# A change to a kernel

A Trainium2 kernel in raw Bass. Each change is traced through the code before it is run; then its result is given, and at the end why.

## The inputs

From the reference program:

~~~python
D_MODEL = 1024
BATCH = 1
SEQ = 256
DEPTH = 2
H_A = 8
DH_A = 128
D_CQ = 256
ROT_A = DH_A // 4
H_IDX = 8
D_IDX = 64
ROT_IDX = D_IDX // 4
TOPK_MAX = 256
Q_BLOCK = 128
ROPE_THETA = 500000.0
MAX_POS_OFFSET = 1024
N_R = 64
H_R = D_MODEL // N_R
D_R = H_R * N_R
LORA_W = 64
LORA_A = 64
LORA_V = 32
LORA_G = 128
GN_EPS = 64e-5
D_FF = ((8 * D_MODEL // 3 + 127) // 128) * 128
CONV_W = 3
LN_EPS = 1e-5
ATT_SIZES = (D_CQ, DH_A, DH_A, D_IDX, H_IDX)
RWKV_SIZES = (D_R, D_R, D_R, LORA_W, LORA_A, LORA_G)
N_ATT = sum(ATT_SIZES)
N_GATE = 2 * D_MODEL
N_RWKV = sum(RWKV_SIZES)
N_IN0 = N_ATT + N_GATE + N_RWKV
N_IN = N_IN0 + LORA_V
kernel_name = 'hybrid_dsa_rwkv7_deepnorm_trunk'
~~~

The reference program's inputs, by name, type and shape:

~~~text
x: float32 [1, 256, 1024]
positions: int32 [1, 256]
w_in0: float32 [1024, 5960]
w_in_rest: float32 [1, 1024, 5992]
b_gate: float32 [2, 2048]
g_cq: float32 [2, 256]
w_uq: float32 [2, 256, 1024]
w_iq: float32 [2, 256, 512]
g_ik: float32 [2, 64]
b_ik: float32 [2, 64]
w_oa: float32 [2, 1024, 1024]
mu_rwkv: float32 [2, 3328]
mu_vres: float32 [1, 32]
w0: float32 [2, 1024]
w2: float32 [2, 64, 1024]
a0: float32 [2, 1024]
a2: float32 [2, 64, 1024]
v0: float32 [1, 1024]
v2: float32 [1, 32, 1024]
g2: float32 [2, 128, 1024]
k_k: float32 [2, 1024]
k_a: float32 [2, 1024]
r_k: float32 [2, 16, 64]
g_lnx: float32 [2, 1024]
b_lnx: float32 [2, 1024]
w_ob: float32 [2, 1024, 1024]
w_out: float32 [2, 1024, 1024]
ln1_g: float32 [2, 1024]
ln1_b: float32 [2, 1024]
w_up: float32 [2, 1024, 5632]
conv_w: float32 [2, 3, 2816]
conv_b: float32 [2, 2816]
w_down: float32 [2, 2816, 1024]
ln2_g: float32 [2, 1024]
ln2_b: float32 [2, 1024]
~~~

## The kernel

This version passes the check below. Parts that the changes do not touch are left out, as marked.

~~~python
import math
from contextlib import ExitStack
import numpy as np
import concourse.bass as bass
from concourse import mybir
F32 = mybir.dt.float32
F32R = mybir.dt.float32r
I32 = mybir.dt.int32
U32 = mybir.dt.uint32
ALU = mybir.AluOpType
ACT = mybir.ActivationFunctionType
AX = mybir.AxisListType.X
P = 128
D = 1024
T = 256
DEPTH = 2
TT = T // P
KB = D // P
ALPHA = (2 * DEPTH) ** 0.25
H_A, DH_A, D_CQ, ROT_A = 8, 128, 256, 32
# ... lines 21 to 28 left out
N_ATT = D_CQ + 2 * DH_A + D_IDX + H_IDX
N_GATE = 2 * D
# ... lines 31 to 35 left out
CH = 64
NCH = T // CH
GROUPS = 4
GB = KB // GROUPS
NU = GB * NCH
NEG = -1e30
# ... lines 42 to 66 stand in the diff
    s += [("down", i) for i in range(FB)]
    return s
def rkv_slots(g):
    return [("rkv", 8 * t + GB * g + b) for t in range(3) for b in range(GB)]
SLOTS = [(l, *s) for l in range(DEPTH) for s in stream_order(l)]
SLOT_AT = {s: n for n, s in enumerate(SLOTS)}
SPLIT = ("oa", "ob", "out", "up", "down")
SPLITS = [s for s in SLOTS if s[1] in SPLIT]
SPLIT_AT = {s: m for m, s in enumerate(SPLITS)}
NS = 4
# ... lines 77 to 96 left out
    def inc(self, r, name):
        self.next += 1
        assert self.value[r, name] == self.next, (r, name, self.value[r, name], self.next)
        return self.sem, 1
def trunk(nc, x_in, pos_in, stream, lora_in, cpar_in, rpar_in, const_in, masks_in, out):
    ctx = ExitStack()
    with ctx:
        def sb(name, shape, dt=F32):
            return ctx.enter_context(nc.sbuf_tensor(name, shape, dt))
        rounded = {}
# ... lines 107 to 122 left out
        ring = sb("ring", [P, RING, D])
        x_tok = sb("x_tok", [P, TT, D])
        xT = sb_or_parts("xT", [P, KB, T])
        gates = sb_or_parts("gates", [P, 2 * KB, T])
        yb = sb_or_parts("yb", [P, KB, T])
        oT = sb_or_parts("oT", [P, H_A, T])
# ... lines 129 to 155 left out
        rs_ks, vs_dC = sb_or_parts("rs_ks", [P, 2, GB, T]), sb_or_parts("vs_dC", [P, 2, GB, T])
        tha_kkn, X_Y = sb_or_parts("tha_kkn", [P, 2, GB, T]), sb_or_parts("X_Y", [P, 2, NU, CH])
        rs, ks = rs_ks[:, 0, :, :], rs_ks[:, 1, :, :]
        vs_own, dC = vs_dC[:, 0, :, :], vs_dC[:, 1, :, :]
        tha, kkn = tha_kkn[:, 0, :, :], tha_kkn[:, 1, :, :]
        dA, dB, tmp = sb("dA", [P, GB, T]), sb("dB", [P, GB, T]), sb("tmp", [P, GB, T])
        gT = sb("gT", [P, GB, T])
        arc = sb_or_parts("arc", [P, NU, 2, CH])
        qiT = arc[:, :, :, :].rearrange("p (h a) b s -> p h (a b s)", h=4)
        vtmp = scratch[:, 1024:1536]
        a_bd, r_bd = sb_or_parts("a_bd", [P, NU, P]), sb_or_parts("r_bd", [P, NU, P])
        b_bd, k_bd, v_bd = sb_or_parts("b_bd", [P, NU, P]), sb_or_parts("k_bd", [P, NU, P]), sb("v_bd", [P, NU, P])
        W_bd = k_bd
        kt_bd = v_bd
        nT_bd, ak_bd = sb_or_parts("nT_bd", [P, NU, P]), sb_or_parts("ak_bd", [P, NU, P])
        rb_bd, rk_bd = sb_or_parts("rb_bd", [P, NU, P]), sb_or_parts("rk_bd", [P, NU, P])
        bt_bd = sb("bt_bd", [P, NU, P])
        Y_bd, y_bd = sb_or_parts("Y_bd", [P, NU, P]), sb("y_bd", [P, NU, P])
# ... lines 174 to 176 left out
        Zs, Qs, S = sb("Zs", [P, GB, CH]), sb("Qs", [P, GB, CH]), sb("S", [P, 2, GB, CH])
        Sa = sb("Sa", [P, GB, CH])
        pend = sb("pend", [P, 2, GB, NCH])
# ... lines 180 to 184 left out
        lnrow = [bt_bd[:, :, :].rearrange("p u s -> p (u s)"), v_bd[:, :, :].rearrange("p u s -> p (u s)")]
        def words(name):
            t = rounded[name]
            if len(t.shape) == 3:
                return t[:, :, :].rearrange("p a b -> p (a b)")
# ... lines 190 to 208 stand in the diff
        def by_unit(t):
            return t.rearrange("p b (c s) -> p (b c) s", s=CH)
        def vs(r):
            g = r % GROUPS
# ... lines 213 to 226 left out
        landed = [sem(f"slot{i}_landed") for i in range(RING)]
# ... lines 228 to 238 left out
        def pair_slots(n):
            kind, i = n
# ... lines 241 to 246 left out
        for l in L2:
            seen = []
            for s in stream_order(l):
                kind, i = s
# ... lines 251 to 260 left out
        act_dense = Steps(sem("act_dense"), [sum([[n] if n[0] in shifted + ("gate",) else
                                                  [n, (n, "tanh"), (n, "hi")] if n[0] == "up" else []
                                                  for k, n in pairs if k == l], []) for l in L2])
        dve_dense = Steps(sem("dve_dense"), [sum([[n] if n[0] in shifted + ("oa", "ob") else
                                                  [(n, "conv1"), (n, "conv"), (n, "silu"), (n, "whole"), n] if n[0] == "up" else []
                                                  for k, n in pairs if k == l], []) for l in L2])
        def pair_free(l, n):
            return act_dense(l, n) if n[0] == "gate" else dve_dense(l, (n, "whole") if n[0] == "up" else n)
        def by_layer(name, steps):
            return Steps(sem(name), [steps] * DEPTH)
        def by_round(name, steps):
            return Steps(sem(name), [steps] * R)
# ... lines 273 to 279 stand in the diff
        act_x = by_layer("act_x", [f"T{i}" for i in range(4)] + ["Aax"] + [f"U{i}" for i in range(4)] + ["Bax"])
        dve_par = by_layer("dve_par", ["dpar", "lsig"])
        dve_x = by_layer("dve_x", [f"mix{i}" for i in range(4)]
                         + sum([[f"{w}add", f"{w}st", f"{w}mv", f"{w}c", f"{w}n"] for w in "AB"], []))
        act_lora = by_layer("act_lora", ["tanh"])
        pool_x = by_layer("pool_x", ["Aeps", "A", "Beps", "B"])
        pe_att = by_layer("pe_att", ["cqT", "kT", "qiT", "qT"] + [f"s{i}" for i in range(6)]
                          + sum([[f"lg{g}", f"pT{g}", f"o{g}"] for g in range(GROUPS)], []))
        act_att = by_layer("act_att", ["p", "ssq", "cqT", "kT", "qi", "q0", "q1", "qiT", "qT"]
                           + [f"s{i}" for i in range(6)]
                           + sum([[f"e{g}", f"pT{g}", f"o{g}"] for g in range(GROUPS)], []))
# ... lines 291 to 302 left out
        dve_prep = Steps(sem("dve_prep"), [["s", "cum", "cp", "pend", "ss", "rnT"]
                                           + (["v1", "v2", "v"] if r >= GROUPS else [])
                                           + ["kkn", "k2", "kb", "arc", "bneg", "kp", "rkk"] for r in range(R)])
# ... lines 306 to 319 left out
        dve_y = by_round("dve_y", ["m", "m2", "yc", "v8", "yr", "yb1", "yb"])
# ... lines 321 to 324 left out
        def _(sp):
            sp.dma_start(x_tok[:, :, :], x_in.rearrange("(a p) d -> p a d", p=P)).then_inc(inputs_in, 16)
            sp.dma_start(const[:, :], const_in).then_inc(inputs_in, 16)
            for n in range(RING):
                sp.dma_start(ring[:, n, :], stream[n]).then_inc(landed[n], 16)
# ... lines 330 to 332 left out
            def refill(n, k, wait, value):
                sp.wait_ge(wait, value)
                src = stream[n] if isinstance(n, int) else stream[bass.ds(n, 1)].rearrange("a p d -> p (a d)")
                sp.dma_start(ring[:, k, :], src).then_inc(landed[k], 16)
            n = RING
            while n < len(SLOTS):
# ... lines 339 to 342 left out
                wait = dve_split.sem if split else slot_used
                less = n - SPLIT_AT[SLOTS[n - RING]] - 1 if split else RING - 1
                first, last = -(-n // RING), end // RING
                for m in range(n, first * RING):
                    refill(m, m % RING, wait, m - less)
                with sp.Fori(first, last) as i:
                    for k in range(RING):
                        refill(i * RING + k, k, wait, i * RING + (k - less))
                for m in range(last * RING, end):
                    refill(m, m % RING, wait, m - less)
# ... lines 353 to 356 left out
        @block.gpsimd
        def _(pool):
            def zero_bd(l):
# ... lines 360 to 369 stand in the diff
            def small_rows(l):
                if l:
                    pool.wait_ge(*pe_wkv(GROUPS * l - 1, "zg"))
# ... lines 373 to 377 left out
            def norm_rows(l, w):
                i = "AB".index(w)
                if i == 0:
                    pool.wait_ge(*pe_wkv(GROUPS * (l + 1) - 1, f"y{NCH - 1}"))
# ... lines 382 to 401 left out
            for l in L2:
# ... lines 403 to 405 left out
                pool.wait_ge(*act_att(l, "ssq"))
# ... lines 407 to 414 left out
                for g in range(GROUPS):
                    r = GROUPS * l + g
                    pool.wait_ge(*dve_prep(r, "arc"))
                    if r:
                        pool.wait_ge(*pe_wkv(r - 1, f"y{NCH - 1}"))
                    pool.wait_ge(*(pool_y(r - 1, "rstd") if g else pool_prep(r, "rn")))
                    steps = [("abd0", a_bd, 0, 0), ("abd1", a_bd, 0, 1), ("rbd0", r_bd, 1, 0), ("rbd", r_bd, 1, 1)]
                    for name, dst, j, h in steps:
                        pool.tensor_copy(dst[q64(h), :, q64(h)], arc[q64(h), :, j, :]).then_inc(*pool_bd.inc(r, name))
# ... lines 424 to 426 left out
                    pool.wait_ge(*dve_y(r, "v8"))
# ... lines 428 to 437 left out
        def _(pe):
            def slot(l, kind, i):
                n = SLOT_AT[l, kind, i]
                pe.wait_ge(landed[n % RING], 16 * (n // RING + 1))
                return ring[:, n % RING, :]
            def pair_pieces(l, n, rhs):
                d = pair_at[l, n]
                dst = tok(d % 2)
                def piece(b, name, k0):
                    if b == 0 and k0 == 0 and d >= 2:
                        pe.wait_ge(*pair_free(*pairs[d - 2]))
                    w = slot(l, *name)
                    for kb in range(k0, k0 + 4):
                        mm = pe.matmul(dst[:, b, :], w[:, kb * P:kb * P + P], rhs[:, kb, :],
                                       start=(kb == 0), stop=(kb == KB - 1))
                    if k0:
                        mm.then_inc(slot_used, 1)
                return [lambda b=b, name=name, k0=k0: piece(b, name, k0)
                        for b, name in enumerate(pair_slots(n)) for k0 in (0, 4)]
            def pair(l, n, rhs):
                for p in pair_pieces(l, n, rhs):
                    p()
            def slot_parts(l, kind, i):
                m = SPLIT_AT[l, kind, i]
                pe.wait_ge(*dve_split(l, m % per_layer))
                return w_hi[m % NS], w_lo[m % NS]
            def product(dst, left, right, start, stop):
                (lh, ll), (rh, rl) = left, right
                pe.matmul(dst, lh, rh, start=start, stop=False)
                pe.matmul(dst, lh, rl, start=False, stop=False)
                return pe.matmul(dst, ll, rh, start=False, stop=stop)
            def split_pair(l, n, rhs):
                d = pair_at[l, n]
                pe.wait_ge(*pair_free(*pairs[d - 2]))
                for b, name in enumerate(pair_slots(n)):
                    w = slot_parts(l, *name)
                    for kb in range(KB):
                        mm = product(tok(d % 2)[:, b, :], [x[:, kb * P:kb * P + P] for x in w], rhs(kb),
                                     kb == 0, kb == KB - 1)
                    mm.then_inc(slot_used, 1)
            def transposed_x(l, w):
                for i in range(4):
                    if i >= 2:
                        pe.wait_ge(*(act_x(l, f"T{i - 2}") if w == "T" else dve_parts(l, f"x{i - 2}")))
# ... lines 482 to 486 left out
            def prep_1(r):
                l, g = divmod(r, GROUPS)
                if g == 0:
                    pe.wait_ge(*act_lora(l, "tanh"))
                    pe.wait_ge(lora_landed, 32 * (l + 1))
                    pe.wait_ge(*act_att(l, "qT"))
                else:
                    pe.wait_ge(*act_att(l, f"o{g - 1}"))
# ... lines 495 to 677 left out
            for l in L2:
# ... lines 679 to 714 left out
                pe.wait_ge(*act_att(l, "cqT"))
# ... lines 716 to 721 left out
                for j in range(2):
                    w = slot(l, "uq", j)
                    if j:
                        pe.wait_ge(*act_att(l, "kT"))
# ... lines 726 to 742 left out
                for i in range(6):
                    pe.wait_ge(*act_att(l, "qiT" if i < 2 else f"s{i - 2}"))
                    heads, t = (range(4 * i, 4 * i + 4), 0) if i < 2 else (range(2 * (i - 2), 2 * (i - 2) + 2), 1)
                    n = T // 2 * (t + 1)
                    for j, h in enumerate(heads):
                        mm = pe.matmul(bank(2 + i % 2)[:, j * n:j * n + n], qiT[:, h // 2, t * P:t * P + P],
# ... lines 749 to 755 stand in the diff
                        piece()
# ... lines 757 to 774 stand in the diff
                    if g + 1 < GROUPS:
# ... lines 776 to 791 stand in the diff
                    for i in range(n):
                        w = slot_parts(l, kind, i)
                        wait(i)
# ... lines 795 to 799 left out
                token_major("out", KB, lambda i: (mix_hi[i], mix_lo[i]),
                            lambda i: pe.wait_ge(*dve_parts(l, f"mix{i // 2}")))
                pe.wait_ge(*dve_x(l, "An"))
                transposed_x(l, "U")
                pe.wait_ge(*dve_parts(l, "x3"))
                for i in range(FB):
                    split_pair(l, ("up", i), lambda kb: (xT_hi[:, kb, :], xT_lo[:, kb, :]))
                token_major("down", FB, lambda i: (hid_hi[i], hid_lo[i]),
                            lambda i: pe.wait_ge(*dve_dense(l, ("up", i))))
        @block.scalar
        def _(act):
# ... lines 811 to 816 left out
            def rkv(l, g, t):
                r = GROUPS * l + g
                if t == 0 and g:
                    act.wait_ge(*dve_wkv(r - 1, "bv"))
                    act.wait_ge(*dve_prep(r - 1, "rkk"))
                dst = [rs[:, :, :], ks[:, :, :], vs(r)][t]
                shift_scaled(l, ("rkv", 3 * g + t), dst, [8 * t + GB * g + b for b in range(GB)])
            def gate(l, i):
                act.wait_ge(*pair_done(l, ("gate", i)))
                src = tok(pair_at[l, ("gate", i)] % 2)
                for b in range(2):
                    last = act.activation(gates[:, 2 * i + b, :], src[:, b, :], ACT.Tanh, scale=0.5,
                                          bias=dp("hgate", 2 * i + b))
                last.then_inc(*act_dense.inc(l, ("gate", i)))
            def xT_out(l, w):
                for i in range(4):
                    act.wait_ge(*pe_x(l, f"{w}{i}"))
                    dst = xT if w == "T" else xT_hi
                    act.copy(dst[:, 2 * i:2 * i + 2, :], tok(i % 2)).then_inc(*act_x.inc(l, f"{w}{i}"))
            def split_hi(l, m):
                k = l * per_layer + m
                n = SLOT_AT[SPLITS[k]]
                act.wait_ge(landed[n % RING], 16 * (n // RING + 1))
                if m >= NS:
                    act.wait_ge(*used(*SPLITS[k - NS]))
                act.copy(w_hi[k % NS], ring[:, n % RING, :]).then_inc(*act_split.inc(l, m))
            def splits_up_to(l, end):
                for m in range(act_split.next - l * per_layer, min(end, per_layer)):
                    split_hi(l, m)
            def prep_kk(r):
                l, g = divmod(r, GROUPS)
                act.wait_ge(*dve_dense(l, ("rkv", 3 * g + 1)))
# ... lines 849 to 853 left out
            def prep_tanh(r, what, bias, dst, src):
                g = r % GROUPS
                act.wait_ge(*pe_prep(r, {"thw": "zw", "tha": "za", "thv": "zv"}[what]))
                for b in range(GB):
                    last = act.activation(dst[:, b, :], tok(src)[:, b, :], ACT.Tanh, scale=0.5, bias=dp(bias, GB * g + b))
                last.then_inc(*act_prep.inc(r, what))
            def prep_exp(r):
                g = r % GROUPS
                act.wait_ge(*dve_prep(r, "cp"))
                act.activation(flat(dA), flat(dB), ACT.Exp, scale=-DECAY).then_inc(*act_prep.inc(r, "P"))
                act.activation(flat(dC), flat(dC), ACT.Exp, scale=-DECAY).then_inc(*act_prep.inc(r, "Pp"))
                act.activation(flat(dB), flat(dB), ACT.Exp, scale=DECAY).then_inc(*act_prep.inc(r, "iP"))
                act.wait_ge(*pe_prep(r, "ss"))
                act.wait_ge(*act_prep(r, "tha"))
                for b in range(GB):
                    last = act.activation(tmp[:, b, :], tha[:, b, :], ACT.Identity, scale=dp("hka", GB * g + b),
                                          bias=dp("omhka", GB * g + b))
                last.then_inc(*act_prep.inc(r, "kt"))
# ... lines 872 to 878 left out
            def att_exp(l, g):
# ... lines 880 to 884 left out
                last.then_inc(*act_att.inc(l, f"e{g}"))
            def att_pT(l, g):
                act.wait_ge(*pe_att(l, f"pT{g}"))
                act.copy(pT, ps[:, 6:8, 0:384]).then_inc(*act_att.inc(l, f"pT{g}"))
            def att_o(l, g):
                act.wait_ge(*pe_att(l, f"o{g}"))
                act.copy(oT[:, 2 * g:2 * g + 2, :], tok(6)).then_inc(*act_att.inc(l, f"o{g}"))
            def levels(r, lev):
# ... lines 893 to 898 left out
            def z_out(r, c):
                act.wait_ge(*pe_wkv(r, f"Z{c}"))
                act.copy(Zs[:, :, :], bank(2)[:, 0:GB * CH].rearrange("p (b s) -> p b s", s=CH)
                         ).then_inc(*act_wkv.inc(r, f"Z{c}"))
# ... lines 903 to 905 left out
            for l in L2:
                r0 = GROUPS * l
# ... lines 908 to 911 left out
                act.copy(p_tok[:, :, 512:N_ATT], bank(4)[:, 0:T].rearrange("p (t n) -> p t n", t=TT)[:, :, 0:N_ATT - 512]
                         ).then_inc(*act_att.inc(l, "p"))
                act.wait_ge(*act_att(l, "p"))
# ... lines 915 to 917 left out
                last.then_inc(*act_att.inc(l, "ssq"))
                act.wait_ge(*dve_par(l, "dpar"))
                shift_scaled(l, ("lora", 0), lora[:, 0:2, :], [24, 25])
                act.wait_ge(*dve_dense(l, ("lora", 0)))
# ... lines 922 to 929 left out
                last.then_inc(*act_att.inc(l, "cqT"))
# ... lines 931 to 934 left out
                act.copy(kiT[q64(1), 1, :], bank(7)[q64(1), T:2 * T]).then_inc(*act_att.inc(l, "kT"))
# ... lines 936 to 939 left out
                last.then_inc(*act_att.inc(l, "qi"))
                for j in range(2):
# ... lines 942 to 944 left out
                    last.then_inc(*act_att.inc(l, f"q{j}"))
# ... lines 946 to 949 left out
                last.then_inc(*act_att.inc(l, "qiT"))
                act.wait_ge(*pe_att(l, "qT"))
                for i in range(4):
                    last = act.copy(qT[:, 2 * i:2 * i + 2, :], tok(4 + i))
                last.then_inc(*act_att.inc(l, "qT"))
                for i in range(6):
                    act.wait_ge(*pe_att(l, f"s{i}"))
                    if i >= 2:
                        act.wait_ge(*dve_att(l, f"s0{4 * i - 5}" if i < 4 else f"s1{2 * (i - 4) + 1}"))
                    act.activation(rel[:, i % 2, :], bank(2 + i % 2), ACT.Relu).then_inc(*act_att.inc(l, f"s{i}"))
                prep_kk(r0)
# ... lines 961 to 970 stand in the diff
                    nxt = g + 1 < GROUPS
                    if r:
                        act.wait_ge(*pe_wkv(r - 1, f"y{NCH - 1}"))
                    act.copy(Y_bd[:, :, :], ident.unsqueeze(1).broadcast_to([P, NU, P]))
                    act.copy(X_bd, ident.unsqueeze(1).broadcast_to([P, NU, P])).then_inc(*act_wkv.inc(r, "reset"))
                    act.wait_ge(*(dve_prep(r, "v") if l else dve_dense(l, ("rkv", 3 * g + 2))))
                    for h in range(2):
                        last = act.copy(v_bd[q64(h), :, q64(h)], by_unit(vs(r))[q64(h)])
                    last.then_inc(*act_wkv.inc(r, "vbd"))
                    act.wait_ge(*pe_wkv(r, "V"))
                    act.copy(Vc[:, :, :], unit64(7)).then_inc(*act_wkv.inc(r, "Vc"))
                    act.wait_ge(*pe_wkv(r, "tokB"))
                    for k in range(2):
                        last = act.copy(bt_bd[:, 4 * k:4 * k + 4, :], units(4)[:, 4 * k:4 * k + 4, :])
                    last.then_inc(*act_wkv.inc(r, "tokB"))
                    act.wait_ge(*pe_wkv(r, "tokK"))
                    for k in range(2):
                        last = act.copy(kt_bd[:, 4 * k:4 * k + 4, :], units(4)[:, 4 * k:4 * k + 4, :])
                    last.then_inc(*act_wkv.inc(r, "tokK"))
                    if g:
                        y_norm(r - 1)
                    act.wait_ge(*pe_wkv(r, "zg"))
# ... lines 993 to 1047 stand in the diff
                    splits_up_to(l, KB + 2 * i + 2 + NS)
                    act.wait_ge(*dve_x(l, f"mix{i}"))
                    act.copy(rounded["gates"][:, KB + 2 * i:KB + 2 * i + 2, :], gates[:, 2 * i:2 * i + 2, :]
                             ).then_inc(*act_parts.inc(l, f"mix{i}"))
                act.mul(flat(x_tok), flat(x_tok), ALPHA).then_inc(*act_x.inc(l, "Aax"))
                splits_up_to(l, 3 * KB + NS)
                xT_out(l, "U")
                act.mul(flat(x_tok), flat(x_tok), ALPHA).then_inc(*act_x.inc(l, "Bax"))
                for i in range(FB):
                    n = ("up", i)
                    act.wait_ge(*pair_done(l, n))
                    if i >= 2:
                        act.wait_ge(*dve_dense(l, ("up", i - 2)))
# ... lines 1061 to 1064 left out
                    act.wait_ge(*dve_dense(l, (n, "conv")))
                    act.activation(th, c, ACT.Tanh, scale=0.5).then_inc(*act_dense.inc(l, (n, "tanh")))
                    splits_up_to(l, 3 * KB + 2 * i + 2 + NS)
                    act.wait_ge(*dve_dense(l, (n, "whole")))
                    act.copy(hid_hi[i], th).then_inc(*act_dense.inc(l, (n, "hi")))
                splits_up_to(l, per_layer)
        @block.vector
        def _(dve):
            def shift_add(l, n, dst, blocks):
# ... lines 1074 to 1078 left out
                last.then_inc(*dve_dense.inc(l, n))
            def rkv(l, g, t):
                dst = [rs[:, :, :], ks[:, :, :], vs(GROUPS * l + g)][t]
                shift_add(l, ("rkv", 3 * g + t), dst, [8 * t + GB * g + b for b in range(GB)])
            def rotate(l, name, x1, x2, f0, nf, heads, out1=None, out2=None):
                o1, o2 = out1 or x1, out2 or x2
# ... lines 1085 to 1096 left out
            def prep_decay(r):
# ... lines 1098 to 1104 left out
                dve.tensor_tensor(flat(dC), flat(dB), flat(dA), ALU.subtract).then_inc(*dve_prep.inc(r, "cp"))
            def prep_sum(r):
                dve.wait_ge(*act_prep(r, "P"))
                dve.tensor_copy(pend[:, r % 2, :, :], dA[:, :, CH - 1::CH]).then_inc(*dve_prep.inc(r, "pend"))
                dve.wait_ge(*pe_prep(r, "ss"))
                dve.tensor_scalar(ssm[:, :], bank(7)[:, 0:8], 1e-24, None, ALU.max).then_inc(*dve_prep.inc(r, "ss"))
            def prep_rn(r):
                dve.wait_ge(*pe_prep(r, "rnT"))
                dve.tensor_copy(rnT[:, :], bank(7)[0:8, 128:256]).then_inc(*dve_prep.inc(r, "rnT"))
                if r >= GROUPS:
                    g = r % GROUPS
                    dve.wait_ge(*act_prep(r, "thv"))
                    if g:
                        dve.wait_ge(*pe_att(r // GROUPS, f"o{g - 1}"))
                    dve.tensor_tensor(y_bd_free(r), flat2(v_first[:, GB * g:GB * g + GB, :]), flat(vs_own), ALU.subtract
                                      ).then_inc(*dve_prep.inc(r, "v1"))
                    dve.wait_ge(*dve_prep(r, "v1"))
                    dve.scalar_tensor_tensor(out=y_bd_free(r), in0=flat(kkn), scalar=1.0, in1=y_bd_free(r), op0=ALU.add,
                                             op1=ALU.mult).then_inc(*dve_prep.inc(r, "v2"))
                    dve.wait_ge(*dve_prep(r, "v2"))
                    dve.scalar_tensor_tensor(out=flat(vs_own), in0=y_bd_free(r), scalar=0.5, in1=flat(vs_own), op0=ALU.mult,
                                             op1=ALU.add).then_inc(*dve_prep.inc(r, "v"))
# ... lines 1127 to 1130 left out
            def prep_rest(r):
                l, g = divmod(r, GROUPS)
                dve.wait_ge(*pe_prep(r, "rnx"))
                for b in range(GB):
                    last = dve.scalar_tensor_tensor(out=kkn[:, b, :], in0=ks[:, b, :], scalar=cp(l, "k_k", GB * g + b),
                                                    in1=tok(6)[:, b, :], op0=ALU.mult, op1=ALU.mult)
                last.then_inc(*dve_prep.inc(r, "kkn"))
                dve.wait_ge(*act_prep(r, "kt"))
                dve.wait_ge(*dve_prep(r, "kkn"))
                dve.tensor_tensor(flat(ks), flat(ks), flat(tmp), ALU.mult).then_inc(*dve_prep.inc(r, "k2"))
                dve.scalar_tensor_tensor(out=flat(tha), in0=flat(tha), scalar=1.0, in1=flat(kkn), op0=ALU.add, op1=ALU.mult
                                         ).then_inc(*dve_prep.inc(r, "kb"))
                dve.tensor_tensor(arc[:, :, 0, :], by_unit(kkn[:, :, :]), by_unit(dC[:, :, :]), ALU.mult)
                dve.tensor_tensor(arc[:, :, 1, :], by_unit(rs[:, :, :]), by_unit(dA[:, :, :]), ALU.mult
                                  ).then_inc(*dve_prep.inc(r, "arc"))
                if g == 0:
                    dve.wait_ge(zeroed, l + 2)
                dve.wait_ge(*act_prep(r, "iP"))
                dve.wait_ge(*dve_prep(r, "kb"))
                for h in range(2):
                    last = dve.scalar_tensor_tensor(out=b_bd[q64(h), :, q64(h)], in0=by_unit(tha[:, :, :])[q64(h)], scalar=-0.5,
                                                    in1=by_unit(dB[:, :, :])[q64(h)], op0=ALU.mult, op1=ALU.mult)
                last.then_inc(*dve_prep.inc(r, "bneg"))
                for h in range(2):
                    last = dve.tensor_tensor(k_bd[q64(h), :, q64(h)], by_unit(ks[:, :, :])[q64(h)],
                                             by_unit(dB[:, :, :])[q64(h)], ALU.mult)
                last.then_inc(*dve_prep.inc(r, "kp"))
# ... lines 1158 to 1199 left out
            def chunk(r, c):
                two = lambda n: bank(n)[:, 0:GB * CH].rearrange("p (b s) -> p b s", s=CH)
                dve.wait_ge(*pe_wkv(r, f"Q{c}"))
                dve.tensor_copy(Qs[:, :, :], two(3)).then_inc(*dve_wkv.inc(r, f"Q{c}"))
                if c < NCH - 1:
                    src = two(4)
                    dve.wait_ge(*pe_wkv(r, f"S{c}"))
                    if c:
                        dve.tensor_tensor(Sa[:, :, :], src, S[:, (c + 1) % 2, :, :], ALU.add
                                          ).then_inc(*dve_wkv.inc(r, f"S{c}a"))
                        dve.wait_ge(*dve_wkv(r, f"S{c}a"))
                        src = Sa[:, :, :]
                    dve.tensor_tensor(S[:, c % 2, :, :], src, pend[:, r % 2, :, c:c + 1].broadcast_to([P, GB, CH]), ALU.mult
                                      ).then_inc(*dve_wkv.inc(r, f"S{c}"))
            def y_center(r):
                dve.wait_ge(*act_y(r, "y"))
                dve.tensor_reduce(g8[:, 0, :], yt[:, :, :], AX, ALU.add).then_inc(*dve_y.inc(r, "m"))
                dve.wait_ge(*dve_y(r, "m"))
                dve.tensor_scalar(g8[:, 1, :], g8[:, 0, :], -1.0 / N_R, None, ALU.mult).then_inc(*dve_y.inc(r, "m2"))
                dve.wait_ge(*dve_y(r, "m2"))
                dve.tensor_tensor(yt[:, :, :], yt[:, :, :], g8[:, 1, :].unsqueeze(2).broadcast_to([P, NU, CH]), ALU.add
                                  ).then_inc(*dve_y.inc(r, "yc"))
            def y_var(r):
                dve.wait_ge(*act_y(r, "sq"))
                dve.tensor_reduce(g8[:, 2, :], sq[:, :, :], AX, ALU.add).then_inc(*dve_y.inc(r, "v8"))
            def y_scale(r):
                dve.wait_ge(*pool_y(r, "rstd"))
                for h in range(2):
                    last = dve.tensor_tensor(y_bd[q64(h), :, q64(h)], yt[q64(h), :, :],
                                             g8[q64(h), 4, :].unsqueeze(2).broadcast_to([64, NU, CH]), ALU.mult)
                last.then_inc(*dve_y.inc(r, "yr"))
            def y_out(r):
                g = r % GROUPS
                dve.wait_ge(*act_y(r, "yn"))
                dve.tensor_tensor(flat(yt), flat(yt), flat(bv), ALU.add).then_inc(*dve_y.inc(r, "yb1"))
                dve.wait_ge(*dve_y(r, "yb1"))
                dve.tensor_tensor(flat2(yb[:, GB * g:GB * g + GB, :]), flat(yt), flat(gT), ALU.mult
                                  ).then_inc(*dve_y.inc(r, "yb"))
# ... lines 1238 to 1255 left out
            def att_norm(l, g):
                dve.wait_ge(*act_att(l, f"e{g}"))
# ... lines 1258 to 1261 left out
                    last = dve.tensor_scalar(lg[:, a:a + n], lg[:, a:a + n], small[:, 40 + j:41 + j], None, ALU.mult)
                last.then_inc(*dve_att.inc(l, f"pn{g}"))
            def splits_up_to(l, end):
                for m in range(dve_split.next - l * per_layer, min(end, per_layer)):
                    k = l * per_layer + m
                    n = SLOT_AT[SPLITS[k]]
                    dve.wait_ge(*act_split(l, m))
                    dve.tensor_tensor(w_lo[k % NS], ring[:, n % RING, :], f32(w_hi[k % NS]), ALU.subtract
                                      ).then_inc(*dve_split.inc(l, m))
            def mix_rest(l, i):
                dve.wait_ge(*act_parts(l, f"mix{i}"))
                parts = rounded["gates"]
                dve.tensor_tensor(parts[:, 2 * i:2 * i + 2, :], gates[:, 2 * i:2 * i + 2, :],
                                  f32(parts[:, KB + 2 * i:KB + 2 * i + 2, :]), ALU.subtract
                                  ).then_inc(*dve_parts.inc(l, f"mix{i}"))
            def layer_norm(l, w, kind, n):
                s = 0.5 if w == "A" else 1.0
                i = 2 * l + "AB".index(w)
                dve.wait_ge(*used(l, kind, n - 1))
# ... lines 1281 to 1333 left out
            for l in L2:
                r0 = GROUPS * l
# ... lines 1336 to 1435 left out
                for g in range(GROUPS):
                    r = r0 + g
                    nxt = g + 1 < GROUPS
                    grams(r)
                    if g:
                        y_scale(r - 1)
                        y_out(r - 1)
                    bonus(r)
                    if nxt:
                        rkv(l, g + 1, 0)
# ... lines 1446 to 1449 left out
                    if nxt:
                        rkv(l, g + 1, 1)
                    att_norm(l, g)
# ... lines 1453 to 1493 stand in the diff
                    dst = flat2(gates[:, KB + 2 * i:KB + 2 * i + 2, :])
                    dve.scalar_tensor_tensor(out=dst, in0=dst, scalar=1.0, in1=bank(pair_at[l, ("ob", i)] % 2), op0=ALU.add,
                                             op1=ALU.mult).then_inc(*dve_dense.inc(l, ("ob", i)))
                    dve.wait_ge(*dve_dense(l, ("ob", i)))
                    a = flat2(gates[:, 2 * i:2 * i + 2, :])
                    dve.tensor_tensor(a, a, dst, ALU.add).then_inc(*dve_x.inc(l, f"mix{i}"))
# ... lines 1500 to 1502 left out
                splits_up_to(l, 3 * KB + NS)
                layer_norm(l, "A", "out", KB)
                for i in range(4):
                    dve.wait_ge(*act_x(l, f"U{i}"))
                    dve.tensor_tensor(xT_lo[:, 2 * i:2 * i + 2, :], tok(i % 2), f32(xT_hi[:, 2 * i:2 * i + 2, :]), ALU.subtract
                                      ).then_inc(*dve_parts.inc(l, f"x{i}"))
                for i in range(FB):
# ... lines 1510 to 1512 left out
                    for k in (1, 2):
                        dve.wait_ge(*(act_dense(l, n) if k == 1 else dve_dense(l, (n, "conv1"))))
                        dve.scalar_tensor_tensor(out=c[:, k:T], in0=src[:, 0, 0:T - k], scalar=cp(l, "conv_w", (2 - k) * FB + i),
                                                 in1=c[:, k:T], op0=ALU.mult, op1=ALU.add
                                                 ).then_inc(*dve_dense.inc(l, (n, "conv1" if k == 1 else "conv")))
                    splits_up_to(l, 3 * KB + 2 * i + 1 + NS)
                    dve.wait_ge(*act_dense(l, (n, "tanh")))
                    dve.scalar_tensor_tensor(out=c, in0=th, scalar=1.0, in1=c, op0=ALU.add, op1=ALU.mult
                                             ).then_inc(*dve_dense.inc(l, (n, "silu")))
                    dve.wait_ge(*dve_dense(l, (n, "silu")))
                    dve.scalar_tensor_tensor(out=th, in0=c, scalar=0.5, in1=src[:, 1, :], op0=ALU.mult, op1=ALU.mult
                                             ).then_inc(*dve_dense.inc(l, (n, "whole")))
                    splits_up_to(l, 3 * KB + 2 * i + 2 + NS)
                    dve.wait_ge(*act_dense(l, (n, "hi")))
                    dve.tensor_tensor(hid_lo[i], th, f32(hid_hi[i]), ALU.subtract).then_inc(*dve_dense.inc(l, n))
# ... lines 1528 to 1563 left out
def kernel(**inputs):
# ... lines 1565 to 1571 left out
    for l in range(DEPTH):
        w_in = a["w_in0"] if l == 0 else a["w_in_rest"][l - 1]
        rw = w_in[:, N_ATT + N_GATE:N_IN0]
        parts = {"att": _blocks(w_in[:, :N_ATT]), "gate": _blocks(w_in[:, N_ATT:N_ATT + N_GATE]),
# ... lines 1576 to 1598 left out
    for name, v in arrays.items():
        arrays[name] = v = np.ascontiguousarray(v)
        args.append(nc.dram_tensor(name, v.shape, mybir.dt.from_np(v.dtype), kind="ExternalInput").ap())
    args.append(nc.dram_tensor("out_dram", (T, D), F32, kind="ExternalOutput").ap())
# ... lines 1603 to 1605 left out
~~~

## The check

Each version is built for the chip and then run in the instruction-level simulator with its race detector on. The run must end, and the outputs must be finite and agree with the reference within bounds. A version can fail by a data race, a semaphore race, a deadlock, NaN or inf, wrong values, a read of memory that it has not written, or a refusal by the build. The simulator fills memory that was never written with NaN and refuses most reads of bytes that still belong to an earlier tile.

## Change 1, to the kernel above

~~~diff
--- before.py
+++ after.py
@@ -42,25 +42,28 @@
 TAKEN = -3e38
 RING = 4
 GATES_FIRST = 3
-GATES_CHUNKS = [0, 0, 0, 2]
-def gate_pairs(g, where):
-    if where == "first":
-        return list(range(GATES_FIRST))
-    if where == "levels":
-        return list(range(KB - 5, KB - 2)) if g == GROUPS - 1 else []
-    start = GATES_FIRST + sum(GATES_CHUNKS[:g]) if g < GROUPS - 1 else KB - 2
-    return list(range(start, start + GATES_CHUNKS[g]))
+GATES_CHUNKS = [1,1,1,2]
+CHUNK_GAPS = 8
+LEVEL_GAPS = [0, 1, 2, 3, 4, 5, 6, 7]
+def chunk_pairs(g):
+    start = GATES_FIRST + sum(GATES_CHUNKS[:g])
+    v = [("rkv", 3 * (g + 1) + 2)] if g + 1 < GROUPS else []
+    return v + [("gate", i) for i in range(start, start + GATES_CHUNKS[g])]
+def chunk_gap(g, piece):
+    return piece * CHUNK_GAPS // max(4 * len(chunk_pairs(g)), CHUNK_GAPS)
+def pairs_done(g, c):
+    return [p for i, p in enumerate(chunk_pairs(g)) if chunk_gap(g, 4 * i + 3) // 2 == c]
 def gate_slots(pairs):
     return [("gate", 2 * i + b) for i in pairs for b in range(2)]
 def stream_order(layer):
     s = [("att", i) for i in range(5)]
     s += [("lora", 0), ("lora", 1)] + ([("vres", 0)] if layer else [])
     s += rkv_slots(0)[:4] + [("iq", 0), ("uq", 0), ("uq", 1)] + rkv_slots(0)[4:]
-    s += gate_slots(gate_pairs(0, "first"))
+    s += gate_slots(range(GATES_FIRST))
     for g in range(GROUPS):
         if g + 1 < GROUPS:
             s += rkv_slots(g + 1)
-        s += gate_slots(gate_pairs(g, "levels") + gate_pairs(g, "chunks"))
+        s += gate_slots([i for kind, i in chunk_pairs(g) if kind == "gate"])
     s += [("oa", i) for i in range(KB)] + [("ob", i) for i in range(KB)] + [("out", i) for i in range(KB)]
     for i in range(FB):
         s += [("up", i), ("up", FB + i)]
@@ -190,19 +193,22 @@
             return t[:, :, :, :].rearrange("p a b c -> p (a b c)")
         def f32(parts):
             return parts.bitcast(F32)
-        w_hi = [words(t) for t in ("rb_bd", "rk_bd", "Y_bd", "arc")]
-        w_lo = [words(t) for t in ("rs_ks", "vs_dC", "tha_kkn", "X_Y")]
-        o_hi = [words(t) for t in ("a_bd", "r_bd")]
-        yb_hi = [words(t) for t in ("b_bd", "k_bd")]
+        w_hi = [words(t) for t in ("arc", "tha_kkn", "b_bd", "rb_bd")]
+        w_lo = [words(t) for t in ("rs_ks", "X_Y", "vs_dC", "Y_bd")]
+        o_hi = [words(t) for t in ("nT_bd", "k_bd")]
+        yb_hi = [words(t) for t in ("a_bd", "r_bd")]
         mix_hi = [rounded["gates"][:, KB + i, :] for i in range(KB)]
         mix_lo = [rounded["gates"][:, i, :] for i in range(KB)]
         xT_hi, xT_lo = rounded["xT"], rounded["oT"]
-        hid_hi = [words(t)[:, T * i:T * i + T] for t in ("a_bd", "r_bd", "b_bd", "k_bd", "nT_bd", "ak_bd") for i in range(4)]
+        hid_hi = [words(t)[:, T * i:T * i + T] for t in ("a_bd", "r_bd", "k_bd", "nT_bd", "ak_bd", "rk_bd") for i in range(4)]
         hid_lo = ([rounded["gates"][:, i, :] for i in range(2 * KB)] + [rounded["yb"][:, i, :] for i in range(KB)])
         def block_of(t, i):
             return t[i // 4][:, T * (i % 4):T * (i % 4) + T]
-        def four(t, k):
-            return t[:, 4 * k:4 * k + 4, :].rearrange("p a b -> p (a b)")
+        def blocks(t, i, n):
+            return t[:, i:i + n, :].rearrange("p a b -> p (a b)")
+        YB_RUNS = [[(0, 4), (4, 2)], [(6, 2)]]
+        def yb_hi_run(i, n):
+            return yb_hi[i // 4][:, T * (i % 4):T * (i % 4 + n)]
         conv = [dA, dB]
         def flat(t):
             return t[:, :, :].rearrange("p a b -> p (a b)")
@@ -273,7 +279,7 @@
         per_layer = len(SPLITS) // DEPTH
         act_split = by_layer("act_split", list(range(per_layer)))
         dve_split = by_layer("dve_split", list(range(per_layer)))
-        parts = ["o", "yb"] + [f"mix{i}" for i in range(4)]
+        parts = ["o0", "o1", "yb0", "yb1"] + [f"mix{i}" for i in range(4)]
         act_parts = by_layer("act_parts", parts)
         dve_parts = by_layer("dve_parts", parts + [f"x{i}" for i in range(4)])
         pe_x = by_layer("pe_x", [f"T{i}" for i in range(4)] + [f"U{i}" for i in range(4)])
@@ -360,10 +366,10 @@
                 again = [a_bd, r_bd, b_bd, k_bd, v_bd, nT_bd, ak_bd, y_bd]
                 if l:
                     pool.wait_ge(*dve_x(l - 1, "Bn"))
-                    again = [a_bd, r_bd, b_bd, k_bd, v_bd, nT_bd, ak_bd, rb_bd, rk_bd, Y_bd]
+                    again = [a_bd, r_bd, b_bd, k_bd, v_bd, nT_bd, ak_bd, rb_bd, rk_bd]
                 else:
                     pool.memset(kiT[:, :, :], 0.0)
-                    again += [rb_bd, rk_bd, Y_bd]
+                    again += [rb_bd, rk_bd]
                 for t in again:
                     last = pool.memset(t[:, :, :], 0.0)
                 last.then_inc(zeroed, 1)
@@ -749,7 +755,7 @@
                                        kiT[:, h % 2, 0:n], start=True, stop=True)
                     mm.then_inc(*pe_att.inc(l, f"s{i}"))
                 r0 = GROUPS * l
-                first = sum([pair_pieces(l, ("gate", i), xT) for i in gate_pairs(0, "first")], [])
+                first = sum([pair_pieces(l, ("gate", i), xT) for i in range(GATES_FIRST)], [])
                 for k, p in enumerate((prep_1, prep_2, prep_3, prep_4)):
                     p(r0)
                     for piece in first[2 * k:2 * k + 2]:
@@ -757,18 +763,13 @@
                 for piece in first[8:]:
                     piece()
                 for g in range(GROUPS):
-                    more = []
+                    gaps = {n: [] for n in range(14 + CHUNK_GAPS)}
                     if g + 1 < GROUPS:
-                        for t in range(3):
-                            more += pair_pieces(l, ("rkv", 3 * (g + 1) + t), xT)
-                    for i in gate_pairs(g, "levels"):
-                        more += pair_pieces(l, ("gate", i), xT)
-                    gate = sum([pair_pieces(l, ("gate", i), xT) for i in gate_pairs(g, "chunks")], [])
-                    gaps = {n: [] for n in range(22)}
-                    for n, p in enumerate(more):
-                        gaps[n].append(p)
-                    for n, p in enumerate(gate):
-                        gaps[14 + n].append(p)
+                        more = pair_pieces(l, ("rkv", 3 * (g + 1)), xT) + pair_pieces(l, ("rkv", 3 * (g + 1) + 1), xT)
+                        for n, p in enumerate(more):
+                            gaps[LEVEL_GAPS[n]].append(p)
+                    for n, p in enumerate(sum([pair_pieces(l, p, xT) for p in chunk_pairs(g)], [])):
+                        gaps[14 + chunk_gap(g, n)].append(p)
                     gaps[6].append(lambda: att_logits(l, g))
                     gaps[10].append(lambda: att_probs(l, g))
                     gaps[12].append(lambda: att_values(l, g))
@@ -776,16 +777,15 @@
                         gaps[13].append(lambda: prep_1(r0 + g + 1))
                     def fill(n):
                         for p in gaps[n]:
-                            if p:
-                                p()
+                            p()
                     wkv(r0 + g, fill)
-                pe.wait_ge(*dve_parts(l, "o"))
+                pe.wait_ge(*dve_parts(l, "o1"))
                 split_pair(l, ("oa", 0), lambda kb: (block_of(o_hi, kb), rounded["oT"][:, kb, :]))
                 split_pair(l, ("oa", 1), lambda kb: (block_of(o_hi, kb), rounded["oT"][:, kb, :]))
                 y_back(r0 + GROUPS - 1)
                 for i in (2, 3):
                     split_pair(l, ("oa", i), lambda kb: (block_of(o_hi, kb), rounded["oT"][:, kb, :]))
-                pe.wait_ge(*dve_parts(l, "yb"))
+                pe.wait_ge(*dve_parts(l, "yb1"))
                 for i in range(4):
                     split_pair(l, ("ob", i), lambda kb: (block_of(yb_hi, kb), rounded["yb"][:, kb, :]))
                 def token_major(kind, n, lhs, wait):
@@ -961,10 +961,11 @@
                 prep_tanh(r0, "thw", "hw0", dA, 6)
                 prep_tanh(r0, "tha", "ha0", tha, 7)
                 prep_exp(r0)
-                gate(l, 0)
+                for i in range(GATES_FIRST)[:1]:
+                    gate(l, i)
                 if l:
                     prep_tanh(r0, "thv", "hv0", kkn, 6)
-                for i in gate_pairs(0, "first")[1:]:
+                for i in range(GATES_FIRST)[1:]:
                     gate(l, i)
                 for g in range(GROUPS):
                     r = r0 + g
@@ -993,55 +994,52 @@
                     if g:
                         act.wait_ge(*dve_y(r - 1, "yb"))
                     act.copy(gT[:, :, :], tok(7)).then_inc(*act_wkv.inc(r, "g"))
-                    more = gate_pairs(g, "levels")
                     if nxt:
                         rkv(l, g + 1, 0)
-                    else:
-                        gate(l, more[0])
                     levels(r, 1)
                     levels(r, 2)
                     levels(r, 3)
                     att_exp(l, g)
                     if nxt:
                         rkv(l, g + 1, 1)
-                    else:
-                        gate(l, more[1])
                     levels(r, 4)
                     att_pT(l, g)
                     levels(r, 5)
                     att_o(l, g)
                     if nxt:
-                        rkv(l, g + 1, 2)
                         prep_kk(r + 1)
                         prep_tanh(r + 1, "thw", "hw0", dA, 6)
                         prep_tanh(r + 1, "tha", "ha0", tha, 7)
-                    else:
-                        gate(l, more[2])
-                    z_out(r, 0)
-                    if nxt:
-                        prep_exp(r + 1)
-                    z_out(r, 1)
-                    for i in gate_pairs(g, "chunks")[:1]:
-                        gate(l, i)
-                    if nxt and l:
-                        prep_tanh(r + 1, "thv", "hv0", kkn, 6)
-                    z_out(r, 2)
-                    z_out(r, 3)
-                    for i in gate_pairs(g, "chunks")[1:]:
-                        gate(l, i)
+                    for c in range(NCH):
+                        z_out(r, c)
+                        if c == 0 and nxt:
+                            prep_exp(r + 1)
+                        for kind, i in pairs_done(g, c):
+                            if kind == "gate":
+                                gate(l, i)
+                            else:
+                                rkv(l, g + 1, 2)
+                        if c == 1 and nxt and l:
+                            prep_tanh(r + 1, "thv", "hv0", kkn, 6)
+                        if not nxt and c in (1, 2):
+                            act.wait_ge(*act_att(l, f"o{g}"))
+                            act.copy(o_hi[c - 1], blocks(oT, 4 * (c - 1), 4)).then_inc(*act_parts.inc(l, f"o{c - 1}"))
+                        if not nxt and c >= 2:
+                            splits_up_to(l, c)
                     act.wait_ge(*pe_wkv(r, f"y{NCH - 1}"))
                     act.copy(yt[:, :, :], unit64(5)).then_inc(*act_y.inc(r, "y"))
                     act.wait_ge(*dve_y(r, "yc"))
                     act.activation(sq[:, :, :], yt[:, :, :], ACT.Square).then_inc(*act_y.inc(r, "sq"))
-                for k in range(2):
-                    last = act.copy(o_hi[k], four(oT, k))
-                last.then_inc(*act_parts.inc(l, "o"))
+                def yb_high(j):
+                    act.wait_ge(*dve_y(r0 + GROUPS - 2 + j, "yb"))
+                    for i, n in YB_RUNS[j]:
+                        last = act.copy(yb_hi_run(i, n), blocks(yb, i, n))
+                    last.then_inc(*act_parts.inc(l, f"yb{j}"))
                 splits_up_to(l, NS)
+                yb_high(0)
+                splits_up_to(l, 2 * NS)
                 y_norm(r0 + GROUPS - 1)
-                act.wait_ge(*dve_y(r0 + GROUPS - 1, "yb"))
-                for k in range(2):
-                    last = act.copy(yb_hi[k], four(yb, k))
-                last.then_inc(*act_parts.inc(l, "yb"))
+                yb_high(1)
                 for i in range(4):
                     splits_up_to(l, 2 * i + 2 + NS)
                 for i in range(4):
@@ -1453,41 +1451,46 @@
                     level(r, 4)
                     level(r, 5)
                     if nxt:
-                        rkv(l, g + 1, 2)
                         prep_decay(r + 1)
-                    chunk(r, 0)
-                    if nxt:
-                        prep_sum(r + 1)
-                    chunk(r, 1)
-                    if nxt:
-                        prep_rn(r + 1)
-                    chunk(r, 2)
-                    if nxt:
-                        prep_rest(r + 1)
-                    chunk(r, 3)
+                    for c in range(NCH):
+                        chunk(r, c)
+                        if any(kind == "rkv" for kind, _ in pairs_done(g, c)):
+                            rkv(l, g + 1, 2)
+                        if nxt and c < NCH - 1:
+                            [prep_sum, prep_rn, prep_rest][c](r + 1)
+                        if not nxt and c in (1, 2):
+                            dve.wait_ge(*act_parts(l, f"o{c - 1}"))
+                            dve.tensor_tensor(blocks(rounded["oT"], 4 * (c - 1), 4), blocks(oT, 4 * (c - 1), 4),
+                                              f32(o_hi[c - 1]), ALU.subtract).then_inc(*dve_parts.inc(l, f"o{c - 1}"))
+                        if not nxt and c >= 2:
+                            splits_up_to(l, c)
                     y_center(r)
                     if nxt:
                         prep_bonus(r + 1)
                     y_var(r)
-                dve.wait_ge(*act_parts(l, "o"))
-                for k in range(2):
-                    last = dve.tensor_tensor(four(rounded["oT"], k), four(oT, k), f32(o_hi[k]), ALU.subtract)
-                last.then_inc(*dve_parts.inc(l, "o"))
-                splits_up_to(l, 2)
-                y_scale(r0 + GROUPS - 1)
-                splits_up_to(l, NS)
-                y_out(r0 + GROUPS - 1)
-                dve.wait_ge(*act_parts(l, "yb"))
-                for k in range(2):
-                    last = dve.tensor_tensor(four(rounded["yb"], k), four(yb, k), f32(yb_hi[k]), ALU.subtract)
-                last.then_inc(*dve_parts.inc(l, "yb"))
-                for i in range(4):
-                    splits_up_to(l, 2 * i + 2 + NS)
+                def yb_low(j):
+                    dve.wait_ge(*act_parts(l, f"yb{j}"))
+                    for i, n in YB_RUNS[j]:
+                        last = dve.tensor_tensor(blocks(rounded["yb"], i, n), blocks(yb, i, n), f32(yb_hi_run(i, n)),
+                                                 ALU.subtract)
+                    last.then_inc(*dve_parts.inc(l, f"yb{j}"))
+                def gated_o(i):
                     dve.wait_ge(*pair_done(l, ("oa", i)))
                     dve.wait_ge(*act_dense(l, ("gate", 7)))
                     dst = flat2(gates[:, 2 * i:2 * i + 2, :])
                     dve.scalar_tensor_tensor(out=dst, in0=dst, scalar=1.0, in1=bank(pair_at[l, ("oa", i)] % 2), op0=ALU.add,
                                              op1=ALU.mult).then_inc(*dve_dense.inc(l, ("oa", i)))
+                splits_up_to(l, NS)
+                y_scale(r0 + GROUPS - 1)
+                splits_up_to(l, NS + 1)
+                gated_o(0)
+                yb_low(0)
+                splits_up_to(l, 2 * NS)
+                y_out(r0 + GROUPS - 1)
+                yb_low(1)
+                for i in range(1, 4):
+                    splits_up_to(l, 2 * i + 2 + NS)
+                    gated_o(i)
                 for i in range(4):
                     splits_up_to(l, KB + 2 * i + 2 + NS)
                     dve.wait_ge(*pair_done(l, ("ob", i)))
~~~

### Trace

1. The hunks, in order.
 - Constants: `GATES_CHUNKS = [1,1,1,2]`, `chunk_pairs`, `chunk_gap` and `pairs_done`. They move `rkv` t=2 of the next group and gates 3 to 5 into chunk gaps; `stream_order` follows.
 - Views: `w_hi`, `w_lo`, `o_hi`, `yb_hi` and `hid_hi` get other buffers; `blocks` and `YB_RUNS` replace `four`.
 - Semaphores: the steps `o`, `yb` become `o0,o1,yb0,yb1`.
 - Pool: `Y_bd` leaves the memset lists.
 - PE: the gap table, and waits on `o1` and `yb1`.
 - Scalar: gates and rkv 2 go inside the chunk loop; o_hi copies and early splits run in the last round; `yb_high` is in two parts.
 - Vector: the same shape, with `gated_o(0)` placed before the yb tail.

2. Schedule arithmetic. `chunk_pairs(0)` = rkv 5, gate 3; g=1 gives rkv 8, gate 4; g=2 gives rkv 11, gate 5; g=3 starts at 3+3=6 and gives gates 6, 7. With `GATES_FIRST = 3`, every gate 0..7 occurs once. Each group has 8 pieces, and `piece * 8 // 8` = piece, so the gaps are 14..21. The first pair ends at piece 3, 3//2 = 1, hence c=1; the second ends at piece 7, hence c=3. Level pieces go to gaps 0..7, eight entries for eight pieces.

3. Does the ring order match the PE order? The stream for a group is rkv t=0,1,2 and then the gate; PE issues t=0 in gaps 0-3, t=1 in 4-7, t=2 in 14-17 and the gate in 18-21. The orders agree, so refills that count `slot_used` remain right. The `act_dense` order is also rkv 0, 1, 2, gate, matching `rkv(l, g + 1, 2)` at c=1 and `gate` at c=3.

4. Banks 0/1. rkv 2 of a group waits through `pair_free(*pairs[d - 2])` for rkv 0, which DVE finishes in the levels. The gate waits for rkv 1, also done in the levels. The next group's rkv 0 waits for rkv 2, freed by DVE at c=1; its rkv 1 waits for the gate, freed by ACT at c=3. For g=3, gate 6 waits on rkv 11 and gate 7 on gate 5. Every owed release comes earlier than its waiter.

5. Can c=1 deadlock? ACT does `z_out(r, 1)` and then needs PE through gap 17. DVE does `chunk(r, 1)`, then rkv 2, then `prep_rn`. PE must reach gap 17 without needing `rnT` or `thv` of round r+1, both of which now follow rkv 2. The position of `fill(17)` relative to the rnx step inside `wkv` is left out. The printed numbering gives two gaps per chunk, and `prep_rn` follows `chunk(r, 1)`. No printed line puts the rnx wait ahead of gap 17; this remains a residual risk.

6. v before use. In layer 1, `prep_rn` reads `vs_own` at "v1". In DVE order the c=1 body runs `rkv(l, g + 1, 2)` first and then `[prep_sum, prep_rn, prep_rest][c]`. ACT's `v_bd` copy waits for `dve_prep(r, "v")` or `dve_dense`. As for overwriting the old v, `rkv` with t=0 already waits for `dve_wkv(r - 1, "bv")` and `rkk`, and ACT's own copy of v precedes it.

7. Early o_hi. `o_hi` = `nT_bd`, `k_bd`, written at c=1 and c=2 of the last round. `k_bd` is also `W_bd`. Could a chunk matmul still read it? The bodies of `wkv` are left out. The printed evidence is that tokK transposes it before `zg`, and the level work precedes Z0; ACT has waited on Z1 and Z2, so earlier PE work is complete. No printed chunk line names `W_bd`. The oT data is covered by `act.wait_ge(*act_att(l, f"o{g}"))`. DVE then overwrites oT blocks 0-3 or 4-7 after `act_parts`, and PE waits for `o1`, the later of the two counts.

8. Early splits. At c=2, m=0 and 1 write `arc`, `tha_kkn` (hi) and `rs_ks`, `X_Y` (lo); at c=3, m=2 writes `b_bd` and `vs_dC`. `arc` was consumed by the pool copies and grams before Z; `tha_kkn` by DVE prep. `b_bd` was consumed by grams and tokB. `X_Y` belongs to the levels; DVE has passed `pe_wkv(r, "Q2")`. `rs`, `ks` and `vs` are read by prep and `bonus`, earlier on DVE. `Y_bd` and `rb_bd`, live in the chunks, belong only to m=3, which runs after `y{NCH - 1}`.

9. Do those slots land? oa slot 0 reuses gate 6's first slot and slot 1 its second, used by gap 17; slots 2 and 3 reuse gate 7's. ACT at c=3 waits for gate 7, gap 21, before split 2. No later DVE step is owed for that on the printed lines.

10. The tail, as a wait graph. DVE performs m=3, `y_scale`, then m=4. ACT's m=4 waits for PE to use m=0 (oa 0), which needs only `o1`, splits 0-1 and gate 6 free. `gated_o(0)` waits for oa 0. `yb_high(0)` waits for round r0+2's `yb`, done after grams. ACT m=7 needs m=3 used, that is oa 1, free since gate 7. PE then does `y_back`, whose `yr` is already done; ACT `y_norm` follows, DVE `y_out`, `yb_high(1)`, `yb_low(1)`. oa 2 needs oa 0 released, done; oa 3 needs `gated_o(1)`, which follows `yb_low(1)` and waits for oa 1 and for gate 7, already done. m=8..11 need m=4..7 used. No circle.

11. yb ranges. Groups 0-2 give blocks 0..5, covered by runs (0,4) in `a_bd` and (4,2) in `r_bd[0:512]`; group 3 gives 6..7 in `r_bd[512:1024]`. The copies follow y3, so both operands are free. The step lists run o0, o1, yb0, yb1, mix on both engines, so the `inc` assertion holds.

12. Reuse and zeros. `hid_hi` needs 22 blocks, and its six buffers of 1024 words hold 24; none is in the new `w_hi` or `w_lo`. Every named buffer comes from `sb_or_parts`, so each has a rounded view. `Y_bd` without its memset: ACT's reset copies the identity over all of [P, NU, P] before any use. `b_bd` and `rb_bd`, dirtied by splits, stay in the layer-1 memset list behind `dve_x(l - 1, "Bn")`. The other new scratch buffers are fully rewritten, or memset, in layer 1.

13. Weighing. No fault appears on printed lines. The riskiest new access is ACT's write to `k_bd` at c=2, closed as far as printed by `act.wait_ge(*pe_wkv(r, f"Z{c}"))` together with the end of the levels; next is the place of gap 17 relative to the unseen rnx step. The forecast is a pass, with deadlock or a data race as the leftover chances.

Verdict before the run: it passes the check (chance of passing: 77 in 100).

### Result

The version failed with a data race.

~~~text
RaceCondition: Single-core race (core 0)
READ(vs_dC) without proper synchronization with prior op WRITE(vs_dC) which is DVE instruction #891, but this READ is only synchronized with DVE instructions through #889.
Prior Instruction I-11620 : DVE TensorScalarPtr wait:S[act_dense]>=98 out=[dt.float32@vs_dC_set+1:[[1024, 128], [1, 255]]] in=[dt.float32@ps_set+512:[[4096, 128], [1, 255]], dt.float32@cpar_set+231:[[394, 128], [1, 1]], dt.float32@vs_dC_set+1:[[1024, 128], [1, 255]]] op0=AluOpType.mult reverse0=False op1=AluOpType.add reverse1=False apply_transpose=False is_tensor_scalar_addr=False is_scalar_tensor_tensor=True is_tensor_tensor_scan=False negate_second_output=False 
Current Instruction I-11626 : DVE TensorTensor wait:S[pe_att]>=35 out=[dt.float32@scratch_set+1024:[[1536, 128], [1, 512]]] in=[dt.float32@v_first_set+512:[[2048, 128], [1, 512]], dt.float32@vs_dC_set:[[1024, 128], [1, 512]]] op=AluOpType.subtract  update:S[dve_prep]++1
~~~

## Trying a fix

The write I-11620 is DVE #891, a `shift_add` instruction that adds into block 0 of `vs_dC`. The read I-11626 is the "v1" subtract of `prep_rn`; its `v_first_set+512` gives GB * g * T = 512, so g=1 in layer 1, r=5. Its only wait shown, `pe_att>=35`, is "o0" of layer 1 (22+10+3). DVE has known completion only through #889. The change moved `rkv(l, g + 1, 2)` from before `prep_decay` and `chunk(r, 0)` to just before `prep_rn`. Step 6 took program order as enough, but a same-engine read after write on DVE needs a wait that covers the write, or an explicit drain, in between. A repair can wait for `("rkv", 3 * g + 2)`, whose increment `shift_add` puts on its last write. Waiting in `prep_rn`, at the read, covers g=1 to 3. Layer 0 skips this read; g=0 runs it outside the moved code.

~~~diff
--- before.py
+++ after.py
@@ -1114,4 +1114,5 @@
                     dve.wait_ge(*act_prep(r, "thv"))
                     if g:
+                        dve.wait_ge(*dve_dense(r // GROUPS, ("rkv", 3 * g + 2)))
                         dve.wait_ge(*pe_att(r // GROUPS, f"o{g - 1}"))
                     dve.tensor_tensor(y_bd_free(r), flat2(v_first[:, GB * g:GB * g + GB, :]), flat(vs_own), ALU.subtract
~~~

The wait counts the last `shift_add` write of the same group, so both blocks of `vs_own` are complete before the subtract. That increment is issued earlier on DVE in the same c=1 body, so the wait adds no cycle and changes no count. ACT's v copy still follows "v". Layer 0's last round, with the early splits, came before this message. The leftover risk is a second fault in layer 1 or in the values. Chance of passing: 87 in 100.

The patched version failed with a data race.

~~~text
RaceCondition: Single-core race (core 0)
READ(rb_bd) without proper synchronization with prior op WRITE(rb_bd_r) which is Activation instruction #691, but this READ is only synchronized with Activation instructions through #688.
Prior Instruction I-9558 : ACT TensorCopy wait:S[slot0_landed]>=784 out=[dt.float32r@rb_bd_r_set:[[1024, 128], [1, 1024]]] in=[dt.float32@ring_set:[[4096, 128], [1, 1024]]]  update:S[act_split]++1
Current Instruction I-6192 :  PE Matmult out=[dt.float32@ps_set+2688:[[4096, 128], [1, 64]]] in=[dt.float32@Qs_set:[[128, 128], [1, 64]], dt.float32@rb_bd_set+256:[[1024, 128], [1, 128]]] start_tensor_calc=True stop_tensor_calc=False tile_size=(128, 128) tile_position=(0, 0) 
~~~

### A second try, on top of the first

The first fault is gone; a second one, which it hid, now shows. The write, ACT #691 (I-9558), waits `slot0_landed>=784` = 16 * 49, so n // RING = 48 and n = 192. Layer 0 has 140 slots and layer 1's oa starts at 140+51 = 191, so this is layer 1's m=1. `per_layer` is 24+66 = 90, so k = 91 and k % NS = 3, `rb_bd`. The read is a chunk matmul over `Qs`, synchronized with ACT only through #688. Step 8 took the buffer from m, which holds in layer 0 only: in layer 1, m=0 and 1 get pairs 2 and 3, so `Y_bd` is hit too. The change's early `splits_up_to(l, c)` exposed this. A repair must keep pair 3 for m=3, so all three users must index by the layer's m; the early splits then stay.

~~~diff
--- before.py
+++ after.py
@@ -467,5 +467,5 @@
                 m = SPLIT_AT[l, kind, i]
                 pe.wait_ge(*dve_split(l, m % per_layer))
-                return w_hi[m % NS], w_lo[m % NS]
+                return w_hi[m % per_layer % NS], w_lo[m % per_layer % NS]
             def product(dst, left, right, start, stop):
                 (lh, ll), (rh, rl) = left, right
@@ -840,5 +840,5 @@
                 if m >= NS:
                     act.wait_ge(*used(*SPLITS[k - NS]))
-                act.copy(w_hi[k % NS], ring[:, n % RING, :]).then_inc(*act_split.inc(l, m))
+                act.copy(w_hi[m % NS], ring[:, n % RING, :]).then_inc(*act_split.inc(l, m))
             def splits_up_to(l, end):
                 for m in range(act_split.next - l * per_layer, min(end, per_layer)):
@@ -1266,5 +1266,5 @@
                     n = SLOT_AT[SPLITS[k]]
                     dve.wait_ge(*act_split(l, m))
-                    dve.tensor_tensor(w_lo[k % NS], ring[:, n % RING, :], f32(w_hi[k % NS]), ALU.subtract
+                    dve.tensor_tensor(w_lo[m % NS], ring[:, n % RING, :], f32(w_hi[m % NS]), ALU.subtract
                                       ).then_inc(*dve_split.inc(l, m))
             def mix_rest(l, i):
~~~

Layer 1 now uses the same pairs as layer 0: `arc` and `tha_kkn` at c=2, `b_bd` at c=3, and `rb_bd` with `Y_bd` only after the last y. Within a layer, k - NS still names the previous user of the same pair, and the first four splits follow the previous layer's end. No count or ring slot changes. The main leftover risk is a layer 1 reader of `vs_dC`, which `bonus` and the v copy should have finished with. Chance of passing: 88 in 100.

The patched version passed the check.

The run confirms the wait and the indexing together. The wait alone was the first try, which ended in the second race; the indexing alone was not run, and nothing here was run on a chip. The patch cures both faults and keeps the early splits. That the pairs 0 to 2 are free at c=2 and c=3 rests partly on left-out lines, those of `wkv` and `bonus`; for that the passing run is the evidence. The second cause says "all three users must index by the layer's m", but any order that keeps pair 3 untouched until the last y would do, such as later splits in layer 1.

## Why change 1 failed

The rule that decides the first fault comes from its message: issue order on one engine does not order a read after a write. Previously `rkv(l, g + 1, 2)` preceded `prep_decay`. `prep_sum` waited for `P`, and ACT's `P` waits for "cp", a later DVE instruction than the add. That chain protected v1.

The second fault's rule is that a buffer still being read by another engine may be refilled only after a wait that follows its last read. Before the change every split of a layer came after the wait for `y{NCH - 1}`, so the pair that layer 1 began with did not matter.

The Trainium skill's VectorE page says DRAIN does not make a same-engine read-after-write safe, but that one intervening DVE op removed the staleness. The `rnT` copy intervenes between the add and v1, so chip harm from the first fault is unclear (not run).

The trace in hindsight. Step 6 reached the right place and closed it wrongly: "In DVE order the c=1 body runs `rkv(l, g + 1, 2)` first". Queue order was taken for completion. The next lines of `prep_rn` showed otherwise: `dve.wait_ge(*dve_prep(r, "v1"))` stands between two DVE instructions, so the kernel itself waits on its own engine. Listing the waits between the moved add and v1 would have shown none that follows the add. Step 1's list of moved pieces should also have asked which round trip the old position gave. Step 13's "No fault appears on printed lines" is false for the same reason: the moved add's call, `prep_rn` and its waits are all printed.

Step 8 is false for layer 1, as the run of the first try showed. It says that `Y_bd` and `rb_bd` "belong only to m=3", but the failing version indexes `w_hi[k % NS]` with `k = l * per_layer + m`, and the inputs fix `per_layer`. Its remainder by `NS` is not 0, so the second layer starts on another pair. The patched version indexes by the layer's own m, which makes step 8's assignment hold in both layers.

To carry over. When a write or a read is moved past a wait, check that a wait that follows the write still stands before each read of its bytes, also where both are on one engine. When slots rotate by a running index, recompute the slots for every layer, not for the first alone.
